# A change to a kernel

A Trainium2 kernel in raw Bass. Each change is traced through the code before it is run; then its result is given, and at the end why.

## The inputs

From the reference program:

~~~python
D_MODEL = 1024
BATCH = 1
SEQ = 1024
DEPTH = 1
CHUNK = 64
Q_BLOCK = 128
EPS = 1e-6
GLA_HEADS = 4
GLA_DK = 64
GLA_DV = 128
GLA_RANK = 16
GLA_TAU = 16.0
SB_HEADS = 8
SB_DH = 64
MEM_LEN = 256
MEM_HEADS = 4
MEM_DH = D_MODEL // MEM_HEADS
PEER_HEADS = 8
PEER_NKEYS = 128
PEER_N = PEER_NKEYS * PEER_NKEYS
PEER_DQ = 256
PEER_TOPK = 16
PEER_TOK_BLOCK = 128
GLA_QK = GLA_HEADS * GLA_DK
GLA_V = GLA_HEADS * GLA_DV
SB_W = SB_HEADS * SB_DH
MIX_W = GLA_V + SB_W
_SPLIT_SIZES = (GLA_QK, GLA_QK, GLA_V, GLA_V, GLA_RANK, SB_W, SB_W, SB_W)
IN_COLS = sum(_SPLIT_SIZES)
kernel_name = "hybrid_gla_stickbreak_peer_block"
_drawn_inputs = setup_inputs
def setup_inputs(seed: int = 0) -> dict:
    key = jax.random.key(seed)
    ks = jax.random.split(key, 24)
    nrm = jax.random.normal
    f32 = jnp.float32
    L, D = DEPTH, D_MODEL
    def gain(k, shape):
        return 1.0 + 0.02 * nrm(k, shape, f32)
    return {
        "x": nrm(ks[0], (BATCH, SEQ, D), f32),
        "mem": nrm(ks[1], (BATCH, MEM_LEN, D), f32),
        "g_mix": gain(ks[2], (L, D)),
        "w_in": nrm(ks[3], (L, D, IN_COLS), f32) * D ** -0.5,
        "w_alpha_up": nrm(ks[4], (L, GLA_RANK, GLA_QK), f32) * GLA_RANK ** -0.5,
        "b_alpha": 0.1 * nrm(ks[5], (L, GLA_QK), f32),
        "g_gla_out": gain(ks[6], (L, GLA_DV)),
        "w_out": nrm(ks[7], (L, MIX_W, D), f32) * MIX_W ** -0.5,
        "g_mem_q": gain(ks[8], (L, D)),
        "g_mem_kv": gain(ks[9], (L, D)),
        "w_mq": nrm(ks[10], (L, D, D), f32) * D ** -0.5,
        "w_mkv": nrm(ks[11], (L, D, 2 * D), f32) * D ** -0.5,
        "w_mo": nrm(ks[12], (L, D, D), f32) * D ** -0.5,
        "g_ffn": gain(ks[13], (L, D)),
        "w_pq": nrm(ks[14], (L, D, PEER_HEADS * PEER_DQ), f32) * D ** -0.5,
        "sub_keys": nrm(ks[15], (L, PEER_HEADS, 2, PEER_NKEYS, PEER_DQ // 2), f32) * (PEER_DQ // 2) ** -0.5,
        "peer_u": nrm(ks[16], (L, PEER_N, D), f32) * D ** -0.5,
        "peer_v": nrm(ks[17], (L, PEER_N, D), f32) * (PEER_HEADS * PEER_TOPK) ** -0.5,
        "g_final": gain(ks[18], (D,)),
    }
def setup_inputs(seed=0):
    import zlib
    import numpy as np
    out = dict(_drawn_inputs(seed))
    spreads = {}
    factors = {'g_mix': 2.894,
     'b_alpha': 3.241,
     'g_gla_out': 6.735,
     'g_mem_q': 8.0,
     'g_mem_kv': 8.0,
     'g_ffn': 64.0,
     'g_final': 8.446}
    for name, (base, spread) in spreads.items():
        noise = np.random.default_rng([zlib.crc32(name.encode()), seed]).standard_normal(out[name].shape)
        drawn = base * np.exp(spread * noise) if base else spread * noise
        out[name] = __import__('jax').numpy.asarray(drawn.astype(out[name].dtype))
    for name, factor in factors.items():
        out[name] = (out[name] * factor).astype(out[name].dtype)
    return out
~~~

## The kernel

This version passes the check below. Parts that the changes do not touch are left out, as marked.

~~~python
from contextlib import ExitStack
import concourse.bass as bass
from concourse import mybir
F32 = mybir.dt.float32
F32R = mybir.dt.float32r
U32 = mybir.dt.uint32
ALU = mybir.AluOpType
ACT = mybir.ActivationFunctionType
AX = mybir.AxisListType.X
ds = bass.ds
P = 128
SEQ = 1024
D = 1024
KT = D // P
NB = SEQ // P
HALF = 512
EPS = 1e-6
GLA_HEADS, GLA_DK, GLA_DV, RANK, TAU = 4, 64, 128, 16, 16.0
CHUNK = 64
SUB = 16
NSUB = CHUNK // SUB
SB_HEADS, SB_DH = 8, 64
MEM, MEM_HEADS, MEM_DH = 256, 4, 256
MB = MEM // P
PH, NKEYS, TOPK = 8, 128, 16
# ... lines 26 to 31 left out
        self.eng, self.sem, self.n = eng, sem, 0
# ... lines 33 to 39 left out
def wait_alone(co, eng, sem, value):
    eng.wait_ge(sem, value)
    eng.sem_inc(co.steps, 1)
# ... lines 43 to 47 left out
    def sem(self, name):
        self.phase_sems.append(self.nc.alloc_semaphore(name=name))
        return self.phase_sems[-1]
# ... lines 51 to 61 left out
    def sb(self, name, shape, dt=F32, ctx=None):
        return (ctx or self.ctx).enter_context(self.nc.sbuf_tensor(name, shape, dt))
# ... lines 64 to 85 left out
def rstd_steps(link, nc, ms, v, t, y):
    for _ in range(2):
        link(nc.vector.tensor_tensor(t, y, y, ALU.mult))
        link(nc.vector.tensor_tensor(t, t, v, ALU.mult))
        link(nc.vector.tensor_scalar(t, t, -0.5, 1.5, ALU.mult, ALU.add))
        link(nc.vector.tensor_tensor(y, y, t, ALU.mult))
def norm_phase(co, name, tok, nb, gain, feat, rstd, loads=()):
    nc = co.nc
    sem = lambda n: co.sem(f"{name}_{n}")
    landed = [sem(f"landed{i}") for i in range(len(loads))]
# ... lines 96 to 100 left out
    S = 2
    hi, lo = feat
    with ExitStack() as cx:
# ... lines 104 to 106 left out
        xs = co.sb(f"{name}_xs", [P, S, D], ctx=cx)
        full = co.sb(f"{name}_full", [P, S, KT, P], ctx=cx)
        pt = [cx.enter_context(nc.psum_tensor(f"{name}_pt{j}", [P, KT, P], F32)) for j in range(S)]
        junk = [cx.enter_context(nc.psum_tensor(f"{name}_junk{j}", [P, D], F32)) for j in range(2)]
# ... lines 111 to 116 left out
        def _(sp):
            for s, (dst, src) in zip(landed, loads):
# ... lines 119 to 121 left out
        def _(act):
            act.preload_act_table_set(LN_EXP)
            link = Chain(act, act_done)
            for b in range(0, nb, 2):
                if loads:
                    act.wait_ge(landed[b // per], 16)
                link(nc.scalar.activation(junk[0][:, :], tok[:, b, :], ACT.Square, accum_out=ms[:, b:b + 1]))
            act.sem_inc(sums_a, 1)
# ... lines 130 to 142 left out
        def _(dve):
            link = Chain(dve, done)
            for b in range(1, nb, 2):
                if loads:
                    dve.wait_ge(landed[b // per], 16)
                link(nc.vector.tensor_tensor_reduce(junk[1][:, :], tok[:, b, :], tok[:, b, :], 1.0, 0.0,
                                                    ALU.mult, ALU.add, ms[:, b:b + 1]))
            dve.wait_ge(sums_a, 1)
            nc.vector.tensor_scalar(var[:, :], ms[:, :], 1.0 / D, EPS, ALU.mult, ALU.add).then_inc(var_ready, 1)
            dve.wait_ge(guess_ready, 1)
            rstd_steps(link, nc, ms[:, :], var[:, :], tmp[:, :], rstd)
            dve.sem_inc(rstd_ready, 1)
            dve.sem_inc(gained, S)
            dve.sem_inc(parted, S)
            def take(b, s):
                dve.wait_ge(turned, b + (1 + S))
                dve.wait_ge(parted, b + 1)
                nc.vector.tensor_tensor(full[:, s, :, :], pt[s][:, :, :], gain.unsqueeze(2).broadcast_to([P, KT, P]),
                                        ALU.mult).then_inc(gained, 1)
# ... lines 162 to 166 left out
        def _(pe):
            pe.sem_inc(turned, S)
# ... lines 169 to 176 left out
class Weights:
    def __init__(self, co, name, ctx, n, per, piece, raw_slots=4, U=4):
        self.co, self.n, self.per, self.piece, self.R, self.U = co, n, per, piece, raw_slots, U
        sem = lambda what: co.nc.alloc_semaphore(name=f"{name}_{what}")
        self.landed = [sem(f"landed{j}") for j in range(raw_slots)]
        self.hi_ready, self.ready, self.used = sem("hi_ready"), sem("ready"), sem("used")
# ... lines 183 to 187 left out
        self.co.upcoming = self
        return self
    def begin(self):
        self.co.phase_sems += self.landed + [self.hi_ready, self.ready, self.used]
    def load(self, sp, m, r):
        sp.dma_start(self.raw[:, r, :], self.piece(m)).then_inc(self.landed[r], 16)
# ... lines 194 to 198 left out
        U, R, n = self.U, self.R, self.n
# ... lines 200 to 211 left out
    def highs(self, act, n, j):
        act.wait_ge(self.landed[j % self.R], self.turn(n, j))
        act.wait_ge(self.used, self.per * (n + 1))
# ... lines 215 to 222 left out
def feature_gemm_phase(co, name, act_t, width, w, out):
# ... lines 224 to 227 left out
    bank_full, bank_free = w.used, co.sem(f"{name}_bank_free")
    n_tiles, U = w.n, w.U
    xh, xl = act_t
    with ExitStack() as cx:
# ... lines 232 to 241 left out
        def _(pe):
            pe.sem_inc(bank_full, 2 * parts)
# ... lines 244 to 259 left out
        def _(dve):
            dve.sem_inc(bank_free, U * parts)
# ... lines 262 to 268 left out
def token_gemm_phase(co, name, act_t, nb, w, evac, loads=(), beside=None):
    nc = co.nc
    w.begin()
    piece_done, bank_free = w.used, co.sem(f"{name}_bank_free")
# ... lines 273 to 277 left out
    with ExitStack() as cx:
# ... lines 279 to 291 left out
        def _(pe):
            pe.sem_inc(piece_done, 2 * nb)
# ... lines 294 to 311 left out
        def _(dve):
            dve.sem_inc(bank_free, nb)
# ... lines 314 to 330 left out
def decay_phase(co, act_t, w_alr, w_up, b_alpha, decay):
    nc = co.nc
    sem = lambda n: co.sem(f"decay_{n}")
# ... lines 334 to 337 left out
    with ExitStack() as cx:
# ... lines 339 to 392 left out
        def _(dve):
# ... lines 394 to 397 left out
            for p in range(2):
                link(nc.vector.tensor_scalar(gate[:, p, :], pg[:, p, :], ba[:, p:p + 1], None, ALU.add))
                dve.sem_inc(gate_ready, 1)
            for p in range(2):
# ... lines 402 to 405 left out
                link(nc.vector.tensor_tensor_scan(decay[:, p, :], keep[:, :], gate[:, p, :], 0.0, ALU.mult, ALU.add))
    co.end_phase()
def gla_phase(co, feat, tok, decay, act_t, w, out):
    nc = co.nc
    sem = lambda n: co.sem(f"gla_{n}")
# ... lines 411 to 415 left out
    half_full, half_free = w.used, sem("half_free")
    NC = P // CHUNK
    HALVES = SEQ // HALF
    with ExitStack() as cx:
# ... lines 420 to 463 left out
        def _(dve):
# ... lines 465 to 469 left out
            def operand(b, s):
# ... lines 471 to 489 left out
                nc.vector.scalar_tensor_tensor(qh[:, s, :, :], q, GLA_DK ** -0.5, eq[:, :, :], ALU.mult, ALU.mult)\
                    .then_inc(done, 1)
                nc.vector.scalar_tensor_tensor(qi[:, s, :, :], q, GLA_DK ** -0.5, ei[:, :, :], ALU.mult, ALU.mult)\
                    .then_inc(done, 1)
                dve.wait_ge(exps, 4 * b + 3)
                for a in range(2):
                    kk = feat[:, F_KG + a, ds(b * P, P)].rearrange("p (c t) -> p c t", c=NC)
                    nc.vector.tensor_tensor(kh[:, s, a, :, :, :], ek[:, a, :, :, :],
                                            kk.unsqueeze(2).broadcast_to([P, NC, NSUB, CHUNK]), ALU.mult).then_inc(done, 1)
                dve.wait_ge(exps, 4 * b + 4)
                link.n += 4
                link(nc.vector.tensor_tensor(kd[:, s, :, :], ed[:, :, :], k, ALU.mult))
                dve.sem_inc(operands, 1)
                w.lows(dve, b, s)
            def attend(b, s):
# ... lines 505 to 508 left out
                for h in range(2):
                    for c in range(NC):
                        rows = slice(c * CHUNK, (c + 1) * CHUNK)
                        link(nc.vector.tensor_tensor(
                            atv[rows, :, h, c * CHUNK:(c + 1) * CHUNK], pa[h][rows, :, :],
                            mask[rows, c:c + 1, :].broadcast_to([CHUNK, 2, CHUNK]), ALU.mult))
                dve.sem_inc(masked, 1)
                empty(b, 0)
                for c in range(NC):
# ... lines 518 to 520 left out
                    for a in range(2):
                        link(nc.vector.scalar_tensor_tensor(state[:, 1 - c, a, :], state[:, c, a, :],
                                                            end[:, s, a, c:c + 1], pst[c][:, a, :], ALU.mult, ALU.add))
                    dve.sem_inc(state_ready, 1)
            dve.sem_inc(half_free, 1)
            steps(dve, operand, attend)
        @block.scalar
        def _(act):
# ... lines 529 to 548 left out
            act.sem_inc(o_free, 2)
            steps(act, operand, attend)
        @block.tensor
        def _(pe):
# ... lines 553 to 560 left out
            pe.sem_inc(half_full, 2 * HALVES)
            with pe.Fori(0, NB // 2) as i:
                for s in range(2):
# ... lines 564 to 588 left out
                    for c in range(NC):
                        rows = slice(c * CHUNK, (c + 1) * CHUNK)
# ... lines 591 to 593 left out
                        for h in range(2):
                            feats = slice(h * CHUNK, (h + 1) * CHUNK)
                            for a in range(2):
                                last = nc.tensor.matmul(po[h][rows, a, :], qi[feats, s, a, rows], state[feats, c, a, :],
# ... lines 598 to 602 left out
                        for h in range(2):
                            feats = slice(h * CHUNK, (h + 1) * CHUNK)
                            for a in range(2):
                                hd = 2 * a + h
                                last = nc.tensor.matmul(pst[c][feats, a, :], kt[rows, s, hd * GLA_DK:(hd + 1) * GLA_DK],
                                                        vb[rows, s, hd * GLA_DV:(hd + 1) * GLA_DV], start=True, stop=True)
                        last.then_inc(sums, 1)
    co.end_phase()
def gla_norm_phase(co, heads, tok, ms, gain, mix_t):
    nc = co.nc
    sem = lambda n: co.sem(f"glanorm_{n}")
# ... lines 614 to 617 left out
    R = NB * GLA_HEADS
    with ExitStack() as cx:
# ... lines 620 to 632 left out
        def _(dve):
            link = Chain(dve, done)
            nc.vector.tensor_scalar(var, ms, 1.0 / GLA_DV, EPS, ALU.mult, ALU.add).then_inc(var_ready, 1)
            dve.wait_ge(guess_ready, 1)
            rstd_steps(link, nc, ms, var, tmp, rstd)
            def part(b):
                dve.wait_ge(hi_ready, b + 1)
                hi = mix_t[0][:, 0:GLA_HEADS, b * P:(b + 1) * P]
                nc.vector.scalar_tensor_tensor(mix_t[1][:, 0:GLA_HEADS, b * P:(b + 1) * P], pt[b % 2][:, :, :], g[:, 0:1],
                                               hi.bitcast(F32), ALU.mult, ALU.subtract).then_inc(free, 1)
            for b in range(NB):
                dve.wait_ge(gate_ready, b + 1)
                for h in range(GLA_HEADS):
                    oh = heads[:, 0, b, h * GLA_DV:(h + 1) * GLA_DV]
                    last = nc.vector.scalar_tensor_tensor(oh, oh, rstd[:, b * GLA_HEADS + h:b * GLA_HEADS + h + 1],
                                                          tok[:, T_OG - 1, b, h * GLA_DV:(h + 1) * GLA_DV],
                                                          ALU.mult, ALU.mult)
# ... lines 650 to 677 left out
def stick_phase(co, feat, tok, spare, mix_t, negtri, negone):
    nc = co.nc
    sem = lambda n: co.sem(f"stick_{n}")
    z_full, logs, sp_ready, sp_masked, carry_ready, r_full, a_ready, a_masked, pv_done, o_free = (
        sem(n) for n in ("z_full", "logs", "sp_ready", "sp_masked", "carry_ready", "r_full", "a_ready",
                         "a_masked", "pv_done", "o_free"))
# ... lines 684 to 687 left out
    S = 4
    rounds = [[(1, j)] for j in range(2 * QB - 1, QB - 1, -1)] + [[(1, j), (0, j)] for j in range(QB - 1, -1, -1)]
    work = [(h, th, j, max(0, j - QB * th) * P) for r in rounds for th, j in r for h in range(2)]
    before = [max([n for n in range(m) if work[n][:2] == w[:2]], default=m - 2) for m, w in enumerate(work)]
# ... lines 692 to 700 left out
    with ExitStack() as cx:
# ... lines 702 to 714 left out
        def _(pool):
            co.clear_stale(pool)
            pool.sem_inc(carry_ready, C)
            with pool.Fori(0, SB_HEADS // 2) as pr:
# ... lines 719 to 723 left out
                for m in range(N + 2):
                    if m < N:
# ... lines 726 to 730 left out
                        if carries[m]:
# ... lines 732 to 737 left out
                            if c1 < HALF:
                                pool.wait_ge(carry_ready, sum(adds) * pr + (upto(adds, before[m]) + C))
                                ins = pool.tensor_tensor(new[:, c1:], old[:, c1:], sps[:, s, c1:], ALU.add)
# ... lines 741 to 747 left out
        def _(act):
            link = Chain(act, act_done)
            act.preload_act_table_set(LN_EXP)
            act.sem_inc(a_ready, S)
# ... lines 752 to 776 left out
        def _(dve):
            dve.sem_inc(sp_ready, S)
            dve.sem_inc(split, S)
            dve.sem_inc(o_free, 2 * NH)
# ... lines 781 to 784 left out
            with dve.Fori(0, SB_HEADS // 2) as pr:
                for m in range(N + 5):
# ... lines 787 to 789 left out
                    if m < N:
# ... lines 791 to 795 left out
                        nc.vector.scalar_tensor_tensor(sps[:, s, c0:], pz[s][:, c0:], 0.0, t[:, s, c0:],
                                                       ALU.max, ALU.add).then_inc(sp_ready, 1)
# ... lines 798 to 805 left out
                    if 0 <= n < N and last_of[n]:
                        h, th, _, _ = work[n]
                        rows = slice(h * SB_DH, (h + 1) * SB_DH)
                        dve.wait_ge(pv_done, N * pr + (n + 1 + S))
                        hi, lo = (m[rows, ds(GLA_HEADS + pr, 1), th * HALF:(th + 1) * HALF].rearrange("p o t -> p (o t)")
                                  for m in mix_t)
                        nc.vector.tensor_copy(hi, po[h][th][rows, :]).then_inc(hi_ready, 1)
                        dve.wait_ge(hi_ready, 2 * NH * pr + (ended.index((h, th)) + 1))
                        low(nc, lo, po[h][th][rows, :], hi).then_inc(o_free, 1)
        @block.tensor
        def _(pe):
            pe.sem_inc(r_full, S)
            pe.sem_inc(pv_done, S)
            pe.sem_inc(z_full, 1)
            pe.wait_ge(tri_ready, 1)
            with pe.Fori(0, SB_HEADS // 2) as pr:
                wait_alone(co, pe, q_ready, pr + 1)
                wait_alone(co, pe, k_ready, pr + 1)
                for m in range(N + 4):
                    if m < N:
                        h, th, j, c0 = work[m]
                        rows = slice(h * SB_DH, (h + 1) * SB_DH)
                        wait_alone(co, pe, a_ready, N * pr + (m - S + 1 + S))
                        nc.tensor.matmul(pz[m % S][:, c0:], kp[rows, j * P:(j + 1) * P],
                                         qp[rows, th * HALF + c0:(th + 1) * HALF], start=True, stop=False,
# ... lines 831 to 850 left out
                    if 0 <= n < N:
                        h, th, j, c0 = work[n]
                        rows = slice(h * SB_DH, (h + 1) * SB_DH)
                        first = j == QB * th + QB - 1
                        if first:
                            wait_alone(co, pe, o_free, 2 * NH * pr + (ended.index((h, th)) + 1))
# ... lines 857 to 860 left out
                        nc.tensor.matmul(po[h][th][rows, c0:], vp[:, j, rows], aw[:, n % S, c0:], start=first,
                                         stop=(j == 0), skip_group_check=True).then_inc(pv_done, 1)
    co.end_phase()
def memory_attention_phase(co, q_t, k_t, v, out_t):
    nc = co.nc
    sem = lambda n: co.sem(f"mem_{n}")
    q_ready, s_full, max_ready, probs, normed, turned, turned_sb, o_full, o_taken = (
        sem(n) for n in ("q_ready", "s_full", "max_ready", "probs", "normed", "turned", "turned_sb", "o_full", "o_taken"))
# ... lines 869 to 871 left out
    with ExitStack() as cx:
# ... lines 873 to 911 left out
        def _(pe):
            pe.sem_inc(s_full, 2)
# ... lines 914 to 944 left out
        def _(dve):
            link = Chain(dve, done)
            dve.sem_inc(o_taken, 1)
            def maxima(b, s):
# ... lines 949 to 951 left out
                nc.vector.tensor_scalar(neg, mx, -scale, None, ALU.mult).then_inc(max_ready, 1)
            def norms(b, s):
# ... lines 954 to 956 left out
                nc.vector.tensor_tensor(pr[:, s, :, :], pr[:, s, :, :],
                                        inv.unsqueeze(2).broadcast_to([P, MEM_HEADS, MEM]), ALU.mult).then_inc(normed, 1)
# ... lines 959 to 965 left out
                low(nc, lo, po[:, :, :], hi).then_inc(o_taken, 1)
                if more:
                    norms(b + 2, s)
            for b in range(2):
                maxima(b, b)
                norms(b, b)
            each(dve, body)
    co.end_phase()
def key_scores_phase(co, act_t, w, sub_keys, scores):
    nc = co.nc
    sem = lambda n: co.sem(f"keys_{n}")
    NT = 2 * PH
    w.begin()
    U = w.U
    q_full = w.used
    keys_landed, q_sb, s_full, s_taken = (sem(n) for n in ("keys_landed", "q_sb", "s_full", "s_taken"))
    S = 2
    xh, xl = act_t
    with ExitStack() as cx:
        sk = co.sb("keys_sk", [P, NT, P], ctx=cx)
        qt = co.sb("keys_qt", [P, S, SEQ], ctx=cx)
        pq = [cx.enter_context(nc.psum_tensor(f"keys_pq{j}", [P, SEQ], F32)) for j in range(S)]
        pss = [cx.enter_context(nc.psum_tensor(f"keys_ps{j}", [P, NB, P], F32)) for j in range(S)]
        block = cx.enter_context(nc.Block())
        @block.gpsimd
        def _(pool):
            co.clear_stale(pool)
        @block.sync
        def _(sp):
            w.loads(sp, lambda: sp.dma_start(sk[:, :, :], sub_keys).then_inc(keys_landed, 16))
        @block.tensor
        def _(pe):
            pe.sem_inc(s_full, S)
            pe.sem_inc(q_full, S)
            def project(n, j):
                pe.wait_ge(w.ready, n + 1)
                pe.wait_ge(q_sb, n + 1)
                for h in range(SEQ // HALF):
                    cols = slice(h * HALF, (h + 1) * HALF)
                    for k in range(KT):
                        last = product(nc, pq[j % S][:, cols], w.operand(j, slice(k * P, (k + 1) * P)),
                                       (xh[:, k, cols], xl[:, k, cols]), k == 0, k == KT - 1)
                last.then_inc(q_full, 1)
            def products(n, j):
                pe.wait_ge(q_sb, n + (1 + S))
                pe.wait_ge(s_taken, n + 1)
                for b in range(NB):
                    last = nc.tensor.matmul(pss[j % S][:, b, :], qt[:, j % S, b * P:(b + 1) * P],
                                            sk[:, ds(n, 1), :].rearrange("p o c -> p (o c)"), start=True, stop=True)
                last.then_inc(s_full, 1)
            pe.wait_ge(keys_landed, 16)
            ahead(pe, NT, U, project, products)
        def two_ahead(eng, split, take):
            split(0, 0)
            ahead(eng, NT - U, U, lambda n, j: split(n + 1, (j + 1) % U), take)
            split(NT - U + 1, 1)
            for j in range(U):
                if j + 2 < U:
                    split(NT - U + j + 2, j + 2)
                take(NT - U + j, j)
        @block.scalar
        def _(act):
            act.sem_inc(q_sb, S)
            def take(n, j):
                act.wait_ge(q_full, n + (1 + S))
                act.wait_ge(s_full, n + 1)
                nc.scalar.activation(qt[:, j % S, :], pq[j % S][:, :], ACT.Copy).then_inc(q_sb, 1)
            two_ahead(act, lambda n, j: w.highs(act, n, j), take)
        @block.vector
        def _(dve):
            dve.sem_inc(s_taken, S)
            def take(n, j):
                dve.wait_ge(s_full, n + (1 + S))
                nc.vector.tensor_copy(scores[:, :, ds(n, 1), :].rearrange("p b o c -> p (b o) c"),
                                      pss[j % S][:, :, :]).then_inc(s_taken, 1)
            two_ahead(dve, lambda n, j: w.lows(dve, n, j), take)
    co.end_phase()
def expert_phase(co, scores, rstd, uv, g_ffn, g_final, out):
    nc = co.nc
    sem = lambda n: co.sem(f"expert_{n}")
# ... lines 1046 to 1053 stand in the diff
                         "dots", "diag_ready", "row_used", "acc_taken", "var_ready", "guess_ready", "out_ready",
# ... lines 1055 to 1062 stand in the diff
        s_rest = sb("s_rest", [P, NKEYS])
        top = sb("top", [P, 2, TOPK])
        top_i = sb("top_i", [P, 2, TOPK], U32)
        top_f = sb("top_f", [P, 2, TOPK])
        cand = sb("cand", [P, TOPK, TOPK])
        cand_rest = sb("cand_rest", [P, TOPK, TOPK])
        best = sb("best", [P, 2, TOPK])
        best_j = sb("best_j", [P, TOPK], U32)
        pos = sb("pos", [P, 2, TOPK], U32)
        pos_f = sb("pos_f", [P, 2, TOPK])
# ... lines 1073 to 1079 stand in the diff
        dot = sb("dot", [P, 2, TOPK])
        wt = sb("wt", [P, 2, 2, TOPK])
        dg = sb("dg", [P, DG, P])
        acc = cx.enter_context(nc.psum_tensor("expert_acc", [P, D], F32))
        junk = cx.enter_context(nc.psum_tensor("expert_junk", [P, D], F32))
        block = cx.enter_context(nc.Block())
        groups = scores.rearrange("p b (h c) n -> p (b h) (c n)", c=2)
        def over_groups(eng, group, before=None, after=None):
            with eng.Fori(0, NB) as b:
                if before:
                    before(b)
                with eng.Fori(0, PH // 2) as i:
                    for s in range(2):
                        group(PH * b + 2 * i + s, s)
                if after:
                    after(b)
        @block.sync
        def _(sp):
            sp.dma_start(gf[:, :], g_ffn.broadcast_to([P, D])).then_inc(gains_landed, 16)
            sp.dma_start(gl[:, :], g_final.broadcast_to([P, D])).then_inc(gains_landed, 16)
            sp.sem_inc(stored, 16)
            with sp.Fori(0, NB) as b:
                wait_alone(co, sp, out_ready, b + 1)
                sp.dma_start(out[ds(b, 1)].rearrange("o p d -> p (o d)"), ob[:, :]).then_inc(stored, 16)
                wait_alone(co, sp, stored, 16 * b + 32)
        @block.gpsimd
        def _(pool):
            co.clear_stale(pool)
            pool.iota(iota[:, :], pattern=[[1, TOPK]], base=0, channel_multiplier=0,
                      allow_small_or_imprecise_dtypes=True).then_inc(iota_ready, 1)
# ... lines 1110 to 1120 stand in the diff
            link = Chain(dve, done)
            LOWEST = -3.0e38
            def top16(value, index_out, values, rest, flat=lambda x: x):
                for e in range(2):
                    part = slice(8 * e, 8 * e + 8)
                    src = values if e == 0 else rest
                    link(nc.vector.max(value[:, part], src))
                    link(nc.vector.max_index(index_out[:, part], value[:, part], src))
                    if e == 0:
                        link(nc.vector.match_replace(rest, value[:, part], src, LOWEST))
            def select(g, s):
                link.restart()
                wait_alone(co, dve, s_ready, g + 1)
                for c in range(2):
                    top16(top[:, c, :], top_i[:, c, :], s_in[:, s, c, :], s_rest[:, :])
                link(nc.vector.tensor_copy(top_f[:, :, :], top_i[:, :, :]))
                link(nc.vector.tensor_tensor(cand[:, :, :], top[:, 0, :].unsqueeze(2).broadcast_to([P, TOPK, TOPK]),
                                             top[:, 1, :].unsqueeze(1).broadcast_to([P, TOPK, TOPK]), ALU.add))
                flat = lambda x: x[:, :, :].rearrange("p a b -> p (a b)")
                top16(best[:, s, :], best_j[:, :], flat(cand), flat(cand_rest))
                link(nc.vector.tensor_scalar(small[:, s:s + 1], best[:, s, 0:1], -1.0, None, ALU.mult))
                dve.sem_inc(best_ready, 1)
                link(nc.vector.tensor_scalar(pos[:, 0, :], best_j[:, :], 4, None, ALU.logical_shift_right))
                link(nc.vector.tensor_scalar(pos[:, 1, :], best_j[:, :], TOPK - 1, None, ALU.bitwise_and))
                link(nc.vector.tensor_copy(pos_f[:, :, :], pos[:, :, :]))
                for c in range(2):
                    link(nc.vector.tensor_tensor(hot[:, c, :, :], pos_f[:, c, :].unsqueeze(2).broadcast_to([P, TOPK, TOPK]),
                                                 iota[:, :].unsqueeze(1).broadcast_to([P, TOPK, TOPK]), ALU.is_equal))
# ... lines 1149 to 1156 stand in the diff
                link(nc.vector.tensor_scalar(gate[:, s, :], best[:, s, :], small[:, 4 + s:5 + s], None, ALU.mult))
                dve.sem_inc(gate_ready, 1)
# ... lines 1159 to 1166 stand in the diff
                link.restart()
                dve.wait_ge(gains_landed, 32)
                link(nc.vector.scalar_tensor_tensor(xn[:, :], co.H[:, ds(b, 1), :].rearrange("p o d -> p (o d)"),
                                                    rstd[:, ds(b, 1)], gf[:, :], ALU.mult, ALU.mult))
            def after(b):
                link.restart()
                dve.wait_ge(row_used, TOPK * PH * (b + 1) + ROWS)
                link(nc.vector.tensor_copy(hb[:, :], acc[:, :]))
                dve.sem_inc(acc_taken, 1)
                ms, var, tmp, y = (small2[:, j:j + 1] for j in range(4))
                link(nc.vector.tensor_tensor_reduce(junk[:, :], hb[:, :], hb[:, :], 1.0, 0.0, ALU.mult, ALU.add, ms))
                nc.vector.tensor_scalar(var, ms, 1.0 / D, EPS, ALU.mult, ALU.add).then_inc(var_ready, 1)
                dve.wait_ge(guess_ready, b + 1)
                rstd_steps(link, nc, ms, var, tmp, y)
# ... lines 1181 to 1186 stand in the diff
        @block.scalar
        def _(act):
            link = Chain(act, act_done)
            def scores_in(g, s):
                nc.scalar.activation(s_in[:, s, :, :].rearrange("p c n -> p (c n)"),
                                     groups[:, ds(g % G, 1), :].rearrange("p o n -> p (o n)"), ACT.Copy).then_inc(s_ready, 1)
            def exps(g, s):
                act.wait_ge(best_ready, g + 1)
                link(nc.scalar.activation(best[:, s, :], best[:, s, :], ACT.Exp, bias=small[:, s:s + 1],
                                          accum_out=small[:, 2 + s:3 + s]))
                act.sem_inc(exp_ready, 1)
            def group(g, s):
                link.restart()
                act.wait_ge(index_ready, g + 1)
                scores_in(g + 2, s)
# ... lines 1202 to 1208 stand in the diff
                    act.wait_ge(row_used, TOPK * g + r + 1 + ROWS - DG)
                    nc.scalar.activation(dg[:, r % DG, :], co.ident[:, :], ACT.Copy,
                                         scale=wt[:, s, 1, r:r + 1]).then_inc(diag_ready, 1)
            def after(b):
                act.preload_act_table_set(LN_EXP)
                link.restart()
                act.wait_ge(var_ready, b + 1)
                link(nc.scalar.activation(small2[:, 2:3], small2[:, 1:2], ACT.Ln))
                nc.scalar.activation(small2[:, 3:4], small2[:, 2:3], ACT.Exp, scale=-0.5).then_inc(guess_ready, 1)
            scores_in(0, 0)
            scores_in(1, 1)
            exps(0, 0)
            over_groups(act, group, None, after)
        @block.tensor
        def _(pe):
            pe.sem_inc(row_used, ROWS)
            def before(b):
                pe.wait_ge(acc_taken, b + 1)
                for h in range(2):
                    nc.tensor.matmul(acc[:, h * HALF:(h + 1) * HALF], co.ident[:, :],
                                     co.H[:, ds(b, 1), h * HALF:(h + 1) * HALF].rearrange("p o d -> p (o d)"),
# ... lines 1230 to 1239 stand in the diff
    co.end_phase()
def program(nc, a, out):
    with ExitStack() as ctx:
        co = Core(nc, ctx)
        co.steps = ctx.enter_context(nc.semaphore("steps"))
        co.ident = co.sb("ident", [P, P])
        co.H = co.sb("H", [P, NB, D])
        gains = co.sb("gains", [P, 4, KT])
        rstd = co.sb("rstd", [P, NB])
        def halves(name, width, cx):
            return [co.sb(f"{name}_{part}", [P, KT, width], F32R, ctx=cx) for part in ("hi", "lo")]
        mix = ctx.enter_context(ExitStack())
        negtri, negone = co.sb("negtri", [P, P], ctx=mix), co.sb("negone", [P, P], ctx=mix)
        prep = ctx.enter_context(nc.semaphore("prep"))
        gl = ctx.enter_context(nc.semaphore("gl"))
        with nc.Block() as block:
            @block.gpsimd
            def _(pool):
                pool.memset(co.ident[:, :], 0.0).then_inc(prep, 1)
                pool.memset(negone[:, :], -1.0).then_inc(prep, 1)
                pool.memset(negtri[:, :], -1.0).then_inc(prep, 1)
                pool.wait_ge(prep, 3)
                pool.affine_select(out=negtri[:, :], in_=negtri[:, :], compare_op=ALU.is_ge, fill=0.0,
                                   base=0, pattern=[[-1, P]], channel_multiplier=1).then_inc(prep, 1)
                pool.affine_select(out=co.ident[:, :], in_=co.ident[:, :], compare_op=ALU.not_equal, fill=1.0,
                                   base=0, pattern=[[-1, P]], channel_multiplier=1).then_inc(prep, 1)
            @block.sync
            def _(sp):
                sp.dma_start(gains[:, :, :], a['gains'][:, :, :]).then_inc(gl, 16)
                sp.wait_ge(gl, 16)
        xv = a['x'].rearrange("(b p) d -> p b d", p=P)
        loads = [(co.H[:, 2 * j:2 * j + 2, :], xv[:, 2 * j:2 * j + 2, :]) for j in range(4)]
        def pieces(name, n, per, src, cx, **kw):
            return Weights(co, name, cx, n, per, lambda m: src[ds(m, 1)].rearrange("o p c -> p (o c)"), **kw)
        HS = SEQ // HALF
        with mix:
            x_t = halves("x_t", SEQ, mix)
            with ExitStack() as cx:
                heads = co.sb("heads", [P, 1, NB, HALF], ctx=cx)
                def keep(dst):
                    return lambda c, b, bank: nc.vector.tensor_copy(dst[:, ds(c, 1), b, :].rearrange("p o c -> p (o c)"),
                                                                    bank[:, :])
                with ExitStack() as gl:
                    feat = co.sb("feat", [P, F_QS, SEQ], ctx=gl)
                    with ExitStack() as wx:
                        w_values = pieces("values_w", 4, NB, a['w_tok'][0:4], wx).ahead()
                        norm_phase(co, "mixnorm", co.H, NB, gains[:, 0, :], x_t, rstd[:, :], loads=loads)
                        w_feat = pieces("feat_w", F_QS, HS, a['w_feat'][0:F_QS], wx, raw_slots=2).ahead()
                        token_gemm_phase(co, "glavalues", x_t, NB, w_values, keep(heads))
                        feature_gemm_phase(co, "glafeat", x_t, SEQ, w_feat, feat)
                    decay = co.sb("decay", [P, 2, SEQ], ctx=gl)
                    w_stick = pieces("stick_w", NFEAT - F_QS, HS, a['w_feat'][F_QS:NFEAT], gl, raw_slots=2, U=2).ahead()
                    decay_phase(co, x_t, a['w_alr'], a['w_up'], a['b_alpha'], decay)
                    gla_phase(co, feat, heads, decay, x_t, w_stick, co.H)
                tok = co.sb("tok", [P, NTOK - 1, NB, HALF], ctx=cx)
                with ExitStack() as nrm:
                    sq = co.sb("heads_sq", [P, NB, HALF], ctx=nrm)
                    ms = co.sb("heads_ms", [P, NB * GLA_HEADS], ctx=nrm)
                    def squares(link):
                        o = heads[:, 0, :, :]
                        link(nc.vector.tensor_tensor(sq[:, :, :], o, o, ALU.mult))
                        link(nc.vector.tensor_reduce(ms[:, :], sq[:, :, :].rearrange("p b (h e) -> p (b h) e", e=GLA_DV),
                                                     AX, ALU.add))
                    token_gemm_phase(co, "mixtok", x_t, NB, pieces("tok_w", 4 * (NTOK - 1), NB, a['w_tok'][4:4 * NTOK], nrm),
                                     keep(tok), beside=squares)
                    gla_norm_phase(co, heads, tok, ms[:, :], a['g_gla'], x_t)
                stick_phase(co, co.H, tok, heads[:, 0, :, :], x_t, negtri, negone)
            def add(c, b, bank):
                h = co.H[:, b, ds(c * HALF, HALF)]
                return nc.vector.tensor_tensor(h, h, bank[:, :], ALU.add)
            w_out = pieces("out_w", KT, NB, a['w_out'], mix)
            token_gemm_phase(co, "mixout", x_t, NB, w_out, add, loads=loads)
        with ExitStack() as mem:
            k_t = co.sb("k_t", [P, KT, MEM], ctx=mem)
            v_m = co.sb("v_m", [P, MB, D], ctx=mem)
            with ExitStack() as kv:
                m_tok = co.sb("m_tok", [P, MB, D], ctx=kv)
                m_t = halves("m_t", MEM, kv)
                w_mk = pieces("mk_w", KT, 1, a['w_mk'], kv).ahead()
                norm_phase(co, "memnorm", m_tok, MB, gains[:, 2, :], m_t, rstd[:, 0:MB],
# ... lines 1320 to 1324 left out
            y_t = halves("y_t", SEQ, mem)
            with ExitStack() as cx:
# ... lines 1327 to 1333 left out
                token_gemm_phase(co, "memout", y_t, NB, w_mo, add)
        scores = co.sb("scores", [P, NB, 2 * PH, NKEYS])
        with ExitStack() as cx:
            z_t = halves("z_t", SEQ, cx)
# ... lines 1338 to 1340 left out
        expert_phase(co, scores[:, :, :, :], rstd, a['uv'], a['g_ffn'], a['g_final'],
                     out.rearrange("(b p) d -> b p d", p=P))
def kernel(**inputs):
# ... lines 1344 to 1355 left out
    qg, kg, vg, og, alr, qs, ks, vs = np.split(w_in, bounds, axis=1)
    w_mkv = i["w_mkv"][0]
    arrays = {
        "x": i["x"][0],
        "mem": i["mem"][0],
        "gains": np.stack([by_feature(i[n][0]) for n in ("g_mix", "g_mem_q", "g_mem_kv", "g_ffn")], axis=1),
        "w_feat": column_tiles(np.concatenate([qg, kg, qs, ks], axis=1), P),
        "w_tok": column_tiles(np.concatenate([vg, og, vs], axis=1), HALF),
# ... lines 1364 to 1369 left out
        "w_mk": column_tiles(w_mkv[:, :D], P),
        "w_mv": column_tiles(w_mkv[:, D:], HALF),
        "w_mo": column_tiles(i["w_mo"][0], HALF),
        "w_pq": column_tiles(i["w_pq"][0], P),
        "sub_keys": i["sub_keys"][0].reshape(2 * PH, NKEYS, P).transpose(2, 0, 1),
        "uv": np.concatenate([i["peer_u"][0], i["peer_v"][0]], axis=1),
        "g_ffn": i["g_ffn"][0:1],
        "g_final": i["g_final"].reshape(1, D),
# ... lines 1378 to 1382 left out
    out = nc.dram_tensor("out_0", (SEQ, D), F32, kind="ExternalOutput").ap()
    program(nc, a, out)
    r = run_bass_kernel_spmd(nc, [arrays], core_ids=[0])
    return r.results[0]["out_0"].reshape(1, SEQ, D)
~~~

## The check

Each version is built for the chip and then run in the instruction-level simulator with its race detector on. The run must end, and the outputs must be finite and agree with the reference within bounds. A version can fail by a data race, a semaphore race, a deadlock, NaN or inf, wrong values, a read of memory that it has not written, or a refusal by the build. The simulator fills memory that was never written with NaN and refuses most reads of bytes that still belong to an earlier tile.

## Change 1, to the kernel above

~~~diff
--- before.py
+++ after.py
@@ -1046,8 +1046,9 @@
     G = NB * PH
     ROWS = PB = 8
     DG = 4
-    E = 2 * D
-    landed = [sem(f"landed{j}") for j in range(ROWS)]
+    u_landed = [sem(f"u_landed{j}") for j in range(ROWS)]
+    v_landed = [sem(f"v_landed{j}") for j in range(ROWS)]
+    halves = uv.rearrange("e (h d) -> (e h) d", h=2)
     (gains_landed, iota_ready, s_ready, best_ready, exp_ready, index_ready, gate_ready, dots, diag_ready, row_used,
      acc_taken, var_ready, guess_ready, out_ready, stored, done, act_done, dot_done) = (
         sem(n) for n in ("gains_landed", "iota_ready", "s_ready", "best_ready", "exp_ready", "index_ready", "gate_ready",
@@ -1055,8 +1056,7 @@
                          "stored", "done", "act_done", "dot_done"))
     with ExitStack() as cx:
         sb = lambda n, shape, dt=F32: co.sb(f"expert_{n}", shape, dt, ctx=cx)
-        ring = sb("rows", [P, ROWS, E])
-        rows = [ring[:, j, :] for j in range(ROWS)]
+        u_ring, v_ring = sb("u_rows", [P, ROWS, D]), sb("v_rows", [P, ROWS, D])
         gf, gl = sb("gffn", [P, D]), sb("gfinal", [P, D])
         xn, hb, ob = sb("xn", [P, D]), sb("hb", [P, D]), sb("ob", [P, D])
         s_in = sb("s_in", [P, 2, 2, NKEYS])
@@ -1073,7 +1073,7 @@
         iota = sb("iota", [P, TOPK])
         hot = sb("hot", [P, 2, TOPK, TOPK])
         picked = sb("picked", [P, 2, TOPK])
-        index = sb("index", [P, 2, TOPK], U32)
+        index = sb("index", [P, 2, 2, TOPK], U32)
         gate = sb("gate", [P, 2, TOPK])
         small = sb("small", [P, 6])
         small2 = sb("small2", [P, 4])
@@ -1110,11 +1110,16 @@
             def group(g, s):
                 wait_alone(co, pool, index_ready, g + 1)
                 for r in range(TOPK):
+                    wait_alone(co, pool, dots, TOPK * g + r + 1)
+                    pool.indirect_dma_start(
+                        out=u_ring[:, r % ROWS, :], out_offset=None, in_=halves,
+                        in_offset=bass.IndirectOffsetOnAxis(ap=index[:, s, 0, r:r + 1], axis=0),
+                        bounds_check=2 * NKEYS * NKEYS - 1, oob_is_err=False).then_inc(u_landed[r % ROWS], 16)
                     wait_alone(co, pool, row_used, TOPK * g + r + 1)
                     pool.indirect_dma_start(
-                        out=rows[r % ROWS], out_offset=None, in_=uv,
-                        in_offset=bass.IndirectOffsetOnAxis(ap=index[:, s, r:r + 1], axis=0),
-                        bounds_check=NKEYS * NKEYS - 1, oob_is_err=False).then_inc(landed[r % ROWS], 16)
+                        out=v_ring[:, r % ROWS, :], out_offset=None, in_=halves,
+                        in_offset=bass.IndirectOffsetOnAxis(ap=index[:, s, 1, r:r + 1], axis=0),
+                        bounds_check=2 * NKEYS * NKEYS - 1, oob_is_err=False).then_inc(v_landed[r % ROWS], 16)
             over_groups(pool, group)
         @block.vector
         def _(dve):
@@ -1149,8 +1154,10 @@
                     link(nc.vector.tensor_tensor(hot[:, c, :, :], hot[:, c, :, :],
                                                  top_f[:, c, :].unsqueeze(1).broadcast_to([P, TOPK, TOPK]), ALU.mult))
                 link(nc.vector.tensor_reduce(picked[:, :, :], hot[:, :, :, :], AX, ALU.add))
-                link(nc.vector.scalar_tensor_tensor(index[:, s, :], picked[:, 0, :], float(NKEYS), picked[:, 1, :],
+                link(nc.vector.scalar_tensor_tensor(picked[:, 0, :], picked[:, 0, :], float(NKEYS), picked[:, 1, :],
                                                     ALU.mult, ALU.add))
+                for c in range(2):
+                    link(nc.vector.tensor_scalar(index[:, s, c, :], picked[:, 0, :], 2.0, float(c), ALU.mult, ALU.add))
                 dve.sem_inc(index_ready, 1)
                 dve.wait_ge(exp_ready, g + 1)
                 link(nc.vector.reciprocal(small[:, 4 + s:5 + s], small[:, 2 + s:3 + s]))
@@ -1159,8 +1166,8 @@
             def group(g, s):
                 select(g + 1, 1 - s)
                 for r in range(TOPK):
-                    dve.wait_ge(landed[r % ROWS], 16 * (TOPK // ROWS * g + r // ROWS + 1))
-                    link(nc.vector.tensor_tensor_reduce(junk[:, :], rows[r % ROWS][:, 0:D], xn[:, :], 1.0, 0.0,
+                    dve.wait_ge(u_landed[r % ROWS], 16 * (TOPK // ROWS * g + r // ROWS + 1))
+                    link(nc.vector.tensor_tensor_reduce(junk[:, :], u_ring[:, r % ROWS, :], xn[:, :], 1.0, 0.0,
                                                         ALU.mult, ALU.add, dot[:, s, r:r + 1]))
                     dve.sem_inc(dots, 1)
             def before(b):
@@ -1181,6 +1188,7 @@
                 dve.wait_ge(stored, 16 * b + 16)
                 nc.vector.scalar_tensor_tensor(ob[:, :], hb[:, :], y, gl[:, :], ALU.mult, ALU.mult).then_inc(out_ready, 1)
             dve.sem_inc(acc_taken, 1)
+            dve.sem_inc(dots, ROWS)
             dve.wait_ge(iota_ready, 1)
             select(0, 0)
             over_groups(dve, group, before, after)
@@ -1202,7 +1210,7 @@
                 exps(g + 1, 1 - s)
                 act.wait_ge(gate_ready, g + 1)
                 for r in range(TOPK):
-                    act.wait_ge(dots, TOPK * g + r + 1)
+                    act.wait_ge(dots, TOPK * g + (r + 1 + ROWS))
                     link(nc.scalar.activation(wt[:, s, 0, r:r + 1], dot[:, s, r:r + 1], ACT.Gelu))
                     link(nc.scalar.activation(wt[:, s, 1, r:r + 1], wt[:, s, 0, r:r + 1], ACT.Copy,
                                               scale=gate[:, s, r:r + 1]))
@@ -1230,10 +1238,11 @@
                                      start=True, stop=False, skip_group_check=True)
             def group(g, s):
                 for r in range(TOPK):
+                    pe.wait_ge(v_landed[r % ROWS], 16 * (TOPK // ROWS * g + (r // ROWS + 1)))
                     pe.wait_ge(diag_ready, TOPK * g + r + 1)
                     for h in range(2):
                         last = nc.tensor.matmul(acc[:, h * HALF:(h + 1) * HALF], dg[:, r % DG, :],
-                                                rows[r % ROWS][:, D + h * HALF:D + (h + 1) * HALF],
+                                                v_ring[:, r % ROWS, h * HALF:(h + 1) * HALF],
                                                 start=False, stop=False, skip_group_check=True)
                     last.then_inc(row_used, 1)
             over_groups(pe, group, before)
~~~

### Trace

1. The hunks in order.
 - Hunk 1: `landed` (8 semaphores, `E`) becomes `u_landed` and `v_landed` (16), and `halves` views `uv` as [32768, 1024].
 - Hunk 2: `ring` [P,8,2048] becomes `u_ring` and `v_ring`, each [P,8,1024].
 - Hunk 3: `index` grows from [P,2,16] to [P,2,2,16].
 - Hunk 4: the Pool engine issues two gathers per row. The u gather waits on `dots`, the v gather on `row_used`.
 - Hunk 5: `picked[:, 0, :]` is updated in place, and `index[:, s, c, :]` is written as 2·e + c.
 - Hunk 6: the DVE dot waits on `u_landed` and reads `u_ring`.
 - Hunk 7: the DVE adds `sem_inc(dots, ROWS)`.
 - Hunk 8: the ACT wait on `dots` is raised by ROWS.
 - Hunk 9: PE waits on `v_landed` and reads `v_ring`.

2. Space and view. The old ring is 8·2048·4 = 65536 bytes per partition, and the new pair is 2·8·1024·4 = 65536. `index` goes from 128 to 256 bytes. In `"e (h d) -> (e h) d"`, a row of 2048 splits into two contiguous runs of 1024, so row 2e is u and row 2e+1 is v, matching `np.concatenate([peer_u, peer_v], axis=1)`. Eight more semaphores are allocated. The total depends on allocations partly left out, so no sum is formed.

3. Index values. `picked[:,0]*128 + picked[:,1]` is at most 127·128+127 = 16383. Doubling and adding c gives at most 32767, equal to `2 * NKEYS * NKEYS - 1`. The value is far below 2^24, so fp32 is exact. The in-place `scalar_tensor_tensor` reads and writes the same elements in the same positions. Each instruction goes through `link`, and `index_ready` rises after the second write. Operands are SBUF at partition 0 on the Vector engine. This closes.

4. Does the u ring reuse a slot too early? With n = 16g + r, the Pool engine waits for `dots >= n + 1`. The DVE adds 8 first, then 1 per finished dot. For n=0 to 7 the preset covers it. n=8 needs 9, which is dot 0 done. n=100 needs 101, which is dot 92 done. The last, n=1023, needs 1024 = 8 + 1016, which is dot 1015 done. Slot n%8 is free in each case. `u_landed[j]` takes 16 for load n, and load n+8 is issued only after dot n, itself behind the `u_landed` wait. Only one load per semaphore is in flight, and the wait value for n=8 is 16·(0+1+1)=32. This closes.

5. Does the v ring hold? `row_used` starts at 8 and PE adds 1 per row. The v gather n waits for n+1, so matmul n−8 is finished. PE now waits `v_landed[r % ROWS] >= 16 * (2g + r//8 + 1)` before reading. For g=0: r=0 gives 16 and r=8 gives 32. For g=63, r=15 it is 16·128 = 2048, the 128th load of slot 7. The explicit wait replaces the old path landed → dots → diag. This closes.

6. Does ACT read the right dot? ACT waits for `dots >= n + 1 + 8`, which is dot n done. `dot[:, s, r]` is rewritten 32 rows later. The DVE's dot n needs u load n, issued behind v gather n−1's wait for matmul n−9, and that matmul needed ACT's diag n−9. ACT's read of dot n−32 is therefore older. This closes.

7. Can the queues block each other? Pool order is u0, v0, u1, v1 and so on. u(n) needs dot n−8, and v(n) needs matmul n−8. Matmul n−8 needs v(n−8), diag n−8 and dot n−8, which needs u(n−8). ACT's diag n needs matmul n−4. Each of these dependencies points to a smaller n, or within one n to an earlier step of the order gather, dot, diag, matmul. The DVE signals index g+1 before dots g, as the Pool engine needs. The cycle question closes.

8. Who still reads `index` when it is rewritten? `index[:, s]` has two slots. In DVE `group(g, s)`, `select(g + 1, 1 - s)` writes the slot of group g−1. Take g=1: `select(2, 0)` writes `index[:, 0, 0, :]` and `index[:, 0, 1, :]`, the slot of group 0. The readers are group 0's 16 u gathers and 16 v gathers. Before the change, the DVE had waited on `landed` for all 16 rows of group 0, so every gather that used the offsets was complete. After it, the DVE waits only on `u_landed`. The u half is covered: u0 to u15 have all landed.

9. What about the v half? The last DVE wait of group 0 is `u_landed[7] >= 32`, which is u15. On the Pool engine v15 comes after u15, behind `wait_alone(co, pool, row_used, 16)`, which needs matmul 7. u15 landing implies that v14 passed its wait for `row_used >= 15`, matmul 6. It implies nothing about v15. So v15, which takes `index[:, 0, 1, 15:16]`, may still be unissued when the DVE enters `select(2, 0)`.

10. Does another wait in `select(2, 0)` supply the order? Before the index write there is only `wait_alone(co, dve, s_ready, 3)`. That increment is `scores_in(2, 0)`, issued at the start of ACT's group 0 after `index_ready >= 1`, before any diag of group 0. Other operations carry only the DVE's own `link` chain. `dve.wait_ge(exp_ready, g + 1)` stands after `dve.sem_inc(index_ready, 1)`, hence after the write. `exp_ready` for group 1, met in `select(1, 1)`, comes from `exps(1, 1)` at the head of ACT's group 0. No edge leads from v15's use of its offsets to the write.

11. Does the distance in time help? The select runs many DVE operations before the write, so v15 may often be issued first. That is timing, not an order. The Trainium skill says a wait on the DMA's completion semaphore is the ordering available. The DVE waits on no `v_landed`, and only at a token-block end does `after(b)` wait for all `row_used`. The gap is open at g=1 already, and again at the other group changes inside each block.

12. Are other two-slot buffers hurt? `gate[:, 1-s]` is written after `exp_ready >= g+2`, from ACT's group g, after ACT's work on group g−1. `best[:, 1-s]` was last read by `exps(g-1)`, whose `exp_ready` the DVE awaited. `picked` and `hot` are DVE only. These close.

13. Weighing. Ring slots, counts, index arithmetic and progress all hold. One fault remains: the DVE's write of `index[:, 0, 1, :]` in `select(2, 0)` against the read by gather v15 of group 0, with no semaphore path between them on any schedule. With a race detector this is expected as a data race on SBUF. Wrong values would need the write actually to arrive first, which is less likely. The remaining doubt is whether the detector tracks the offset read of an indirect gather.

Verdict before the run: it fails with a data race (chance of passing: 14 in 100).

### Result

The version failed with a data race.

~~~text
RaceCondition: Single-core race (core 0)
WRITE(expert_index) without proper synchronization with prior op READ(expert_index) that updates expert_v_landed7 to 32, but this WRITE only waited on expert_v_landed7 >= 16 since its last clear or decrement (64 increments before that are not counted).
Prior Instruction I-7761 :  PL DMACopy out=[dt.float32@expert_v_rows_set+7168:[[8192, 128], [1, 1024]]] in=[dt.float32@in_uv_set:[[1024, 32768], [1, 1024]], dt.uint32@expert_index_set+31:[[64, 128], [1, 1]], R[Pool_val_32767_7759]] queue=qPoolDynamic mode=Copy oob_is_err=False cce_op=AluOpType.bypass single_packet=False ant_dge_precooked=False  update:S[expert_v_landed7]+=16
Current Instruction I-8275 : DVE TensorScalarPtr wait:S[expert_done]>=28 out=[dt.uint32@expert_index_set+16:[[64, 128], [1, 16]]] in=[dt.float32@expert_picked_set:[[32, 128], [1, 16]], 2, 1] op0=AluOpType.mult reverse0=False op1=AluOpType.add reverse1=False apply_transpose=False is_tensor_scalar_addr=False is_scalar_tensor_tensor=False is_tensor_tensor_scan=False negate_second_output=False  update:S[expert_done]++1
~~~

## Trying a fix

Steps 8 to 10 found it: gather v15 reads `expert_index_set+31` and raises `expert_v_landed7` to 32, while the Vector write at `+16` covers only 16. `row_used >= TOPK * g + ROWS` before `select(g + 1, 1 - s)` supplies all sixteen v gathers through PE's waits.

~~~diff
--- before.py
+++ after.py
@@ -1165,4 +1165,5 @@
                 dve.sem_inc(gate_ready, 1)
             def group(g, s):
+                wait_alone(co, dve, row_used, TOPK * g + ROWS)
                 select(g + 1, 1 - s)
                 for r in range(TOPK):
~~~

At g=1 the wait asks for 24 = 8 + 16, so matmul 15 is done, and PE had waited for v0 to v15. At g=0 the preset 8 meets it. Matmuls of group g-1 need only index, gate and dots already signalled, so no cycle appears. No count changes except `steps`, which gains 64. The remaining risk is a second fault hidden behind the first, such as a semaphore race on the new counters. Chance of passing: 88 in 100.

The patched version passed the check.

The run confirms that the check passes with the added wait; the patched version was not run on a chip. The patch cures the fault but orders more than needed: it holds all of `select(g + 1, 1 - s)` behind the matmuls of group g−1. By the code the wait could stand just before the first `index` write. The forecast's "need only index, gate and dots" is false: PE also waits on `v_landed`, `diag_ready` and `acc_taken`. For group g−1 none of these depends on `select(g + 1, 1 - s)`, so the conclusion that no cycle appears holds.

## Why change 1 failed

The deciding rule, from the message and the code, is that a rewrite of an offset tile must wait for the gather that reads the offsets. Before the change, the DVE's waits on the single `landed` set covered every gather of the slot it was about to reuse. By the code a chip could be harmed: a late gather would fetch another group's v row (not run).

The trace in hindsight. The verdict before the run was right. Steps 9 and 10 decided it, and both hold. Step 12 is inexact in saying that `best[:, 1-s]` was last read by `exps(g-1)`: the DVE's own `gate` multiply reads it after that. That read is on the DVE's `link` chain, so the conclusion of step 12 stands. The result settles the doubt in step 13: the detector does track the offset read of an indirect gather. The message reports the pair of steps 8 to 10 at g=1, in the first loop trip: nothing in this phase clears `expert_v_landed7`, so its value 32 is the second load on slot 7, v15 of group 0, and the 64 uncounted increments came before its last clear or decrement.

To carry over. When one gather is split into two with separate completion semaphores, list everything the old wait protected, the offset tile included, and check that each rewrite of the offsets is ordered behind every gather, in either stream, that reads them.
